# Two-layer network of gated FFNs and a three-branch mixer with LayerNorm

A Trainium2 kernel in Tile, and a series of changes to it. Each change is traced through the code, then its result is given.

The kernel streams 316 weight blocks of [128, 1024] through a `raw` pool and splits each one into a high and a low F32R half in the `ring` pool, so that every product with a weight block is three TensorE matmuls. From block `RING` on, `pump` prepares block i only after block `i - RING` has been marked by `release`, and matmuls take the halves from the dictionaries `whs` and `wls`. Each of the two layers runs an FFN, a mixer (spatial gating, gated recurrence and short convolution) and a second FFN, and each part ends in `down`, which accumulates four PSUM banks and applies LayerNorm to the two row halves `xn[0]` and `xn[1]`. The normalised rows are transposed into `xTh` and `xTl` for the next part. The framework derives the semaphores between engines from the tile accesses, and the FFN and mixer pools open and close one after another above the lasting `const`, `ring`, `raw`, `gb` and `small` pools.

## The inputs

The reference program's inputs, by name, type and shape:

~~~text
x: float32 [1, 256, 1024]
ln_g: float32 [2, 3, 1024]
ln_b: float32 [2, 3, 1024]
ffn_w_gate: float32 [2, 2, 1024, 2816]
ffn_w_up: float32 [2, 2, 1024, 2816]
ffn_w_down: float32 [2, 2, 2816, 1024]
w_in: float32 [2, 1024, 2304]
sgu_ln_g: float32 [2, 256]
sgu_ln_b: float32 [2, 256]
sgu_w: float32 [2, 4, 128, 128]
sgu_b: float32 [2, 4, 128]
sconv_w: float32 [2, 3, 256]
rg_conv_w: float32 [2, 4, 512]
rg_conv_b: float32 [2, 512]
rg_w_a: float32 [2, 8, 64, 64]
rg_b_a: float32 [2, 8, 64]
rg_w_i: float32 [2, 8, 64, 64]
rg_b_i: float32 [2, 8, 64]
rg_lambda: float32 [2, 512]
w_out: float32 [2, 1024, 1024]
~~~

## The kernel

This version passes the check below.

~~~python
import math
import numpy as np
import concourse.bass as bass
import concourse.tile as tile
from concourse import mybir
from concourse.masks import make_identity
F32 = mybir.dt.float32
F32R = mybir.dt.float32r
AF = mybir.ActivationFunctionType
ALU = mybir.AluOpType
PSUM = bass.MemoryType.PSUM
P = 128
D = 1024
S = 256
L = 2
DFF = 2816
KD = D // P
NF = DFF // P
NUNIT = DFF // 256
ALPHA = (2.0 * L) ** 0.25
EPS = 1e-5
RING = 13
RAW = 4
TAIL = 8
NA = 2
C_UV = 0
C_B = 512
C_C = 768
C_X = 1024
C_GATE = 1280
C_XR = 1792
MIX_ORDER = ("xr0", "xr1", "xr2", "xr3", "c0", "x0", "c1", "x1", "b0", "b1")
MIX_BASE = {"xr": C_XR, "c": C_C, "x": C_X, "b": C_B}
OUT_ROWS = (0, 1, 4, 5, 6, 7, 2, 3)
PW = 0
PB = 16
PBA = 20
PBI = 24
PLAM = 28
PS = 32
NPRM = 38
def ffn_units(layer, i):
    na = 0 if (layer == 0 and i == 0) else NA
    return na
def build(tc, a):
    nc = tc.nc
    V, A, G, T = nc.vector, nc.scalar, nc.gpsimd, nc.tensor
    nblk = a["w"].shape[0]
    import contextlib
    st = contextlib.ExitStack()
    ec = st.enter_context
    cpool = ec(tc.tile_pool(name="const", bufs=1))
    ring = ec(tc.tile_pool(name="ring", bufs=RING))
    rawp = ec(tc.tile_pool(name="raw", bufs=RAW))
    gbp = ec(tc.tile_pool(name="gb", bufs=1))
    small = ec(tc.tile_pool(name="small", bufs=4))
    accp = ec(tc.tile_pool(name="acc", bufs=6, space=PSUM))
    trp = ec(tc.tile_pool(name="tr", bufs=2, space=PSUM))
    ec(tc.manual_schedule())
    xTh = cpool.tile([P, KD, S], F32R, name="xTh")
    xTl = cpool.tile([P, KD, S], F32R, name="xTl")
    xn = [cpool.tile([P, D], F32, name=f"xn{h}") for h in range(2)]
    ident = cpool.tile([P, P], F32, name="ident")
    prm = cpool.tile([P, L, NPRM], F32, name="prm")
    der = cpool.tile([P, L, 16], F32, name="der")
    raws, whs, wls = {}, {}, {}
    released = [False] * nblk
    state = {"dma": 0, "prep": 0}
    def dma_next(parts=1):
        i = state["dma"]
        if i >= nblk:
            return
        state["dma"] += 1
        t = rawp.tile([P, D], F32, tag="raw", name="raw")
        w = D // parts
        for j in range(parts):
            nc.sync.dma_start(out=t[:, j * w:(j + 1) * w], in_=a["w"][i][:, j * w:(j + 1) * w])
        raws[i] = t
    def split(out_h, out_l, src):
        A.activation(out=out_h, in_=src, func=AF.Copy)
        V.tensor_tensor(out=out_l, in0=src, in1=out_h.bitcast(F32), op=ALU.subtract)
    def prep_next(parts=1):
        i = state["prep"]
        state["prep"] += 1
        wh = ring.tile([P, D], F32R, tag="wh", name="wh")
        wl = ring.tile([P, D], F32R, tag="wl", name="wl")
        t = raws.pop(i)
        w = D // parts
        for j in range(parts):
            sl = slice(j * w, (j + 1) * w)
            split(wh[:, sl], wl[:, sl], t[:, sl])
        whs[i], wls[i] = wh, wl
        dma_next()
    def pump(n=2):
        while n > 0 and state["prep"] < nblk:
            i = state["prep"]
            if i >= RING and not released[i - RING]:
                return
            prep_next()
            n -= 1
    def release(i):
        released[i] = True
        del whs[i], wls[i]
    pos = {"blk": 0}
    def take(n):
        b = pos["blk"]
        pos["blk"] += n
        return list(range(b, b + n))
    def mm_nat(acc, lh, ll, wh, wl, start, stop):
        T.matmul(out=acc, lhsT=lh, rhs=wh, start=start, stop=False)
        T.matmul(out=acc, lhsT=lh, rhs=wl, start=False, stop=False)
        T.matmul(out=acc, lhsT=ll, rhs=wh, start=False, stop=stop)
    def nat_step(acc, blks, k, h):
        i = blks[k // 2]
        o = (k % 2) * 512
        hs = slice(h * P, (h + 1) * P)
        mm_nat(acc, xTh[:, k, hs], xTl[:, k, hs], whs[i][:, o:o + 512], wls[i][:, o:o + 512],
               k == 0, k == KD - 1)
    def sub_T(out, i, step=None):
        for k in range(KD):
            ks = slice(k * P, (k + 1) * P)
            T.matmul(out=out, lhsT=whs[i][:, ks], rhs=xTh[:, k, :], start=(k == 0), stop=False)
            T.matmul(out=out, lhsT=whs[i][:, ks], rhs=xTl[:, k, :], start=False, stop=False)
            T.matmul(out=out, lhsT=wls[i][:, ks], rhs=xTh[:, k, :], start=False, stop=(k == KD - 1))
        release(i)
    def run_hooks(hooks, s):
        for fn in hooks.pop(s, ()):
            fn()
    class LN:
        def __init__(self, gb, h, accs, scale, eps, last):
            self.g, self.b = gb
            self.h, self.accs, self.scale, self.eps, self.last = h, accs, scale, eps, last
            self.st = small.tile([P, 2, 6], F32, tag="st", name="st")
            self.mv = small.tile([P, 2], F32, tag="mv", name="mv")
        def stats(self, c):
            x = xn[self.h][:, c * 512:(c + 1) * 512]
            V.scalar_tensor_tensor(out=x, in0=x, scalar=self.scale, in1=self.accs[c],
                                   op0=ALU.mult, op1=ALU.add)
            V.bn_stats(out=self.st[:, c, :], in_=x)
        def finish(self):
            mv = self.mv
            V.bn_aggr(out=mv, in_=self.st)
            rs = rstd_of(mv[:, 1:2], self.eps)
            for c in range(2):
                cs = slice(c * 512, (c + 1) * 512)
                x = xn[self.h][:, cs]
                V.scalar_tensor_tensor(out=x, in0=x, scalar=mv[:, 0:1], in1=self.g[:, cs],
                                       op0=ALU.subtract, op1=ALU.mult)
                V.scalar_tensor_tensor(out=x, in0=x, scalar=rs, in1=self.b[:, cs],
                                       op0=ALU.mult, op1=ALU.add)
                if self.last:
                    nc.sync.dma_start(out=a["out"][self.h * P:(self.h + 1) * P, cs], in_=x)
        def trans(self, c):
            t = trp.tile([P, 4, P], F32, tag="tr", name="tr")
            for k in range(4):
                kk = c * 4 + k
                T.transpose(out=t[:, k, :], in_=xn[self.h][:, kk * P:(kk + 1) * P], identity=ident)
            hs = slice(self.h * P, (self.h + 1) * P)
            split(xTh[:, c * 4:(c + 1) * 4, hs], xTl[:, c * 4:(c + 1) * 4, hs], t)
    def rstd_of(var, eps):
        ve = small.tile([P, 1], F32, tag="ve", name="ve")
        V.tensor_scalar(out=ve, in0=var, scalar1=eps, scalar2=None, op0=ALU.add)
        rs = small.tile([P, 1], F32, tag="rs", name="rs")
        G.tensor_tensor(out=rs, in0=ve, in1=mhalf, op=ALU.pow)
        return rs
    def load_gb(layer, n):
        g = gbp.tile([P, D], F32, tag="g", name="g")
        b = gbp.tile([P, D], F32, tag="b", name="b")
        G.dma_start(out=g, in_=a["ln_g"][layer, n].partition_broadcast(P))
        G.dma_start(out=b, in_=a["ln_b"][layer, n].partition_broadcast(P))
        return g, b
    def down(lh, ll, n, tail, gb, scale, eps, last, nxt):
        blks = take(n)
        accs = [[accp.tile([P, 512], F32, tag="acc", name=f"o{h}{c}") for c in range(2)] for h in range(2)]
        def mm(f, h, c):
            hs = slice(h * P, (h + 1) * P)
            cs = slice(c * 512, (c + 1) * 512)
            i = blks[f]
            mm_nat(accs[h][c], lh[:, f, hs], ll[:, f, hs], whs[i][:, cs], wls[i][:, cs], f == 0, f == n - 1)
        for f in range(n - tail):
            for h in range(2):
                for c in range(2):
                    mm(f, h, c)
            release(blks[f])
            pump()
        ln0 = LN(gb, 0, accs[0], scale, eps, last)
        for c in range(2):
            for f in range(n - tail, n):
                mm(f, 0, c)
                pump(1)
            ln0.stats(c)
        ln0.finish()
        ln1 = LN(gb, 1, accs[1], scale, eps, last)
        for j, f in enumerate(range(n - tail, n - 2)):
            for c in range(2):
                mm(f, 1, c)
            release(blks[f])
            if not last and j >= tail - 4:
                ln0.trans(j - (tail - 4))
            pump(1)
        for c in range(2):
            for f in (n - 2, n - 1):
                mm(f, 1, c)
                if c == 1:
                    release(blks[f])
            ln1.stats(c)
        ln1.finish()
        g2 = load_gb(*nxt) if nxt else None
        return ln1, g2
    def ffn(layer, i, ln_prev, gb, nxt, mid=None):
        na = ffn_units(layer, i)
        last = layer == L - 1 and i == 1
        with tc.tile_pool(name=f"f{layer}{i}", bufs=1) as hp, \
                tc.tile_pool(name=f"ft{layer}{i}", bufs=1) as tp:
            hTh = hp.tile([P, NF, S], F32R, name="hTh")
            hTl = hp.tile([P, NF, S], F32R, name="hTl")
            todo = []
            if na:
                ublk = [take(4) for _ in range(na)]
                nats = {}
                for h in range(2):
                    for u in range(na):
                        acc = accp.tile([P, 512], F32, tag="acc", name="gu")
                        for k in range(KD):
                            if h == 0 and u == na - 1 and k in (2, 4):
                                ln_prev.trans(k // 2 - 1)
                            nat_step(acc, ublk[u], k, h)
                            if h == 1 and k % 2 == 1:
                                release(ublk[u][k // 2])
                                pump()
                        th = tp.tile([P, S], F32, tag="thn", name="thn")
                        A.activation(out=th, in_=acc[:, :S], func=AF.Tanh, scale=0.5)
                        V.scalar_tensor_tensor(out=th, in0=th, scalar=1.0, in1=acc[:, :S],
                                               op0=ALU.add, op1=ALU.mult)
                        hn = tp.tile([P, S], F32, tag="hn", name="hn", bufs=2 * na)
                        V.tensor_tensor(out=hn, in0=th, in1=acc[:, S:], op=ALU.mult)
                        todo.append((u, h, hn))
                        pump()
            def hT(u, h, hn):
                t = trp.tile([P, 2, P], F32, tag="tr", name="tr")
                for j in range(2):
                    T.transpose(out=t[:, j, :], in_=hn[:, j * P:(j + 1) * P], identity=ident)
                hs = slice(h * P, (h + 1) * P)
                split(hTh[:, 2 * u:2 * u + 2, hs], hTl[:, 2 * u:2 * u + 2, hs], t)
            for u in range(na, NUNIT):
                b = take(4)
                pg = accp.tile([P, 2, S], F32, tag="acc", name="pg")
                pu = accp.tile([P, 2, S], F32, tag="acc", name="pu")
                for j in range(2):
                    sub_T(pg[:, j, :], b[j])
                    pump()
                th = tp.tile([P, 2, S], F32, tag="th", name="th")
                A.activation(out=th, in_=pg, func=AF.Tanh, scale=0.5)
                V.scalar_tensor_tensor(out=th, in0=th, scalar=1.0, in1=pg, op0=ALU.add, op1=ALU.mult)
                for _ in range(2):
                    if todo:
                        hT(*todo.pop(0))
                for j in range(2):
                    sub_T(pu[:, j, :], b[2 + j])
                    pump()
                hh = tp.tile([P, 2, S], F32, tag="hh", name="hh")
                V.tensor_tensor(out=hh, in0=th, in1=pu, op=ALU.mult)
                split(hTh[:, 2 * u:2 * u + 2, :], hTl[:, 2 * u:2 * u + 2, :], hh)
                if mid:
                    mid(u)
            return down(hTh, hTl, NF, TAIL, gb, 4.0 * ALPHA, 16.0 * EPS, last, nxt)
    def mixer(layer, ln_prev, gb, nxt):
        with tc.tile_pool(name=f"m{layer}", bufs=1) as mp, \
                tc.tile_pool(name=f"mt{layer}", bufs=2) as tp:
            wT = mp.tile([P, 4, P], F32, name="wT")
            wa = mp.tile([P, 4, P], F32, name="wa")
            wi = mp.tile([P, 4, P], F32, name="wi")
            sg = mp.tile([P, S], F32, name="sg")
            sb = mp.tile([P, S], F32, name="sb")
            bs = mp.tile([P, 4], F32, name="bs")
            G.dma_start(out=sg, in_=a["sgu_g"][layer].partition_broadcast(P))
            G.dma_start(out=sb, in_=a["sgu_b"][layer].partition_broadcast(P))
            G.dma_start(out=wT, in_=a["sgu_wT"][layer])
            G.dma_start(out=bs, in_=a["sgu_bT"][layer])
            G.dma_start(out=wa, in_=a["rg_wa"][layer])
            G.dma_start(out=wi, in_=a["rg_wi"][layer])
            for hd in range(4):
                G.affine_select(out=wT[:, hd, :], in_=wT[:, hd, :], pattern=[[1, P]],
                                compare_op=ALU.is_ge, fill=0.0, base=0, channel_multiplier=-1)
            yTh = mp.tile([P, KD, S], F32R, name="yTh")
            yTl = mp.tile([P, KD, S], F32R, name="yTl")
            un = [mp.tile([P, S], F32, name=f"un{h}") for h in range(2)]
            vn = [mp.tile([P, S], F32, name=f"vn{h}") for h in range(2)]
            gT = mp.tile([P, 4, S], F32, name="gT")
            xr = mp.tile([P, 4, S], F32, name="xr")
            ra = mp.tile([P, 4, S], F32, name="ra")
            ib = mp.tile([P, 4, S], F32, name="ib")
            e2 = mp.tile([P, 4, S], F32, name="e2")
            gn = [e2[:, 2 * h:2 * h + 2, :].rearrange("p a b -> p (a b)") for h in range(2)]
            cc = mp.tile([P, 2, S], F32, name="cc")
            cy = mp.tile([P, 2, S], F32, name="cy")
            buv, bgt = take(4), take(4)
            def pc(o):
                return prm[:, layer, o:o + 1]
            def v_norm(h):
                stt = small.tile([P, 6], F32, tag="vst", name="vst")
                mv = small.tile([P, 2], F32, tag="vmv", name="vmv")
                V.bn_stats(out=stt, in_=vn[h])
                V.bn_aggr(out=mv, in_=stt)
                rs = rstd_of(mv[:, 1:2], EPS)
                V.scalar_tensor_tensor(out=vn[h], in0=vn[h], scalar=mv[:, 0:1], in1=sg,
                                       op0=ALU.subtract, op1=ALU.mult)
                V.scalar_tensor_tensor(out=vn[h], in0=vn[h], scalar=rs, in1=sb,
                                       op0=ALU.mult, op1=ALU.add)
            for h in range(2):
                acc = accp.tile([P, 512], F32, tag="acc", name="uv")
                for k in range(KD):
                    nat_step(acc, buv, k, h)
                    if h == 1 and k % 2 == 1:
                        release(buv[k // 2])
                        pump(1)
                A.activation(out=vn[h], in_=acc[:, S:], func=AF.Gelu_apprx_tanh)
                A.activation(out=un[h], in_=acc[:, :S], func=AF.Gelu_apprx_tanh)
                acc = accp.tile([P, 512], F32, tag="acc", name="gate")
                for k in range(KD):
                    if h == 0 and k in (2, 4):
                        ln_prev.trans(k // 2 - 1)
                    nat_step(acc, bgt, k, h)
                    if h == 1 and k % 2 == 1:
                        release(bgt[k // 2])
                        pump(1)
                A.activation(out=gn[h], in_=acc, func=AF.Gelu_apprx_tanh)
                v_norm(h)
                pump(1)
            def gate_T(h):
                t = trp.tile([P, 4, P], F32, tag="tr", name="tr")
                for k in range(4):
                    T.transpose(out=t[:, k, :], in_=gn[h][:, k * P:(k + 1) * P], identity=ident)
                A.activation(out=gT[:, :, h * P:(h + 1) * P], in_=t, func=AF.Copy)
            def col(dst=None):
                acc = accp.tile([P, S], F32, tag="acc", name="col")
                sub_T(acc, take(1)[0])
                return acc
            def xr_sub(k):
                ps = col()
                y = xr[:, k, :]
                A.activation(out=y, in_=ps, func=AF.Identity, scale=pc(PW + k * 4 + 3), bias=pc(PB + k))
                for j in range(1, 4):
                    if j == 2:
                        pump(1)
                    V.scalar_tensor_tensor(out=y[:, j:], in0=ps[:, :S - j], scalar=pc(PW + k * 4 + 3 - j),
                                           in1=y[:, j:], op0=ALU.mult, op1=ALU.add)
                pump()
            def ri_sub(k):
                ps = accp.tile([P, 2, S], F32, tag="acc", name="ri")
                T.matmul(out=ps[:, 0, :], lhsT=wa[:, k, :], rhs=xr[:, k, :], start=True, stop=True)
                T.matmul(out=ps[:, 1, :], lhsT=wi[:, k, :], rhs=xr[:, k, :], start=True, stop=True)
                r, i, e = ra[:, k, :], ib[:, k, :], e2[:, k, :]
                A.activation(out=r, in_=ps[:, 0, :], func=AF.Tanh, scale=0.5, bias=der[:, layer, k:k + 1])
                A.activation(out=i, in_=ps[:, 1, :], func=AF.Tanh, scale=0.5, bias=der[:, layer, 4 + k:5 + k])
                A.activation(out=r, in_=r, func=AF.Exp, scale=der[:, layer, 8 + k:9 + k],
                             bias=der[:, layer, 8 + k:9 + k])
                A.activation(out=e, in_=r, func=AF.Square)
                V.scalar_tensor_tensor(out=i, in0=i, scalar=1.0, in1=xr[:, k, :], op0=ALU.add, op1=ALU.mult)
            def rg_scan():
                A.activation(out=e2, in_=e2, func=AF.Relu, scale=-0.25, bias=quarter)
                A.activation(out=e2, in_=e2, func=AF.Sqrt)
                for k in range(4):
                    V.tensor_tensor(out=ib[:, k, :], in0=ib[:, k, :], in1=e2[:, k, :], op=ALU.mult)
                    V.tensor_tensor_scan(out=xr[:, k, :], data0=ra[:, k, :], data1=ib[:, k, :], initial=0.0,
                                         op0=ALU.mult, op1=ALU.add)
                    V.tensor_tensor(out=ra[:, k, :], in0=xr[:, k, :], in1=gT[:, k, :], op=ALU.mult)
                    split(yTh[:, 2 + k, :], yTl[:, 2 + k, :], ra[:, k, :])
                    pump(1)
            def c_sub(k):
                ps = col()
                A.activation(out=cc[:, k, :], in_=ps, func=AF.Copy)
                pump()
            def x_sub(k):
                ps = col()
                V.tensor_tensor(out=cc[:, k, :], in0=cc[:, k, :], in1=ps, op=ALU.mult)
                y = cy[:, k, :]
                A.activation(out=y, in_=cc[:, k, :], func=AF.Copy, scale=pc(PS + k * 3 + 2))
                for j in range(1, 3):
                    V.scalar_tensor_tensor(out=y[:, j:], in0=cc[:, k, :S - j], scalar=pc(PS + k * 3 + 2 - j),
                                           in1=y[:, j:], op0=ALU.mult, op1=ALU.add)
                pump()
            def b_sub(k):
                ps = col()
                V.tensor_tensor(out=cc[:, k, :], in0=cy[:, k, :], in1=ps, op=ALU.mult)
                split(yTh[:, 6 + k, :], yTl[:, 6 + k, :], cc[:, k, :])
                pump()
            def sgu(h):
                ps = accp.tile([P, 4, 64], F32, tag="acc", name="mix")
                for hd in range(4):
                    T.matmul(out=ps[:, hd, :], lhsT=wT[:, hd, :], rhs=vn[h][:, hd * 64:(hd + 1) * 64],
                             start=True, stop=True)
                for hd in range(4):
                    A.activation(out=vn[h][:, hd * 64:(hd + 1) * 64], in_=ps[:, hd, :], func=AF.Identity,
                                 bias=bs[:, hd:hd + 1])
                V.tensor_tensor(out=un[h], in0=un[h], in1=vn[h], op=ALU.mult)
            def ya_T(h):
                t = trp.tile([P, 2, P], F32, tag="tr", name="tr")
                for j in range(2):
                    T.transpose(out=t[:, j, :], in_=un[h][:, j * P:(j + 1) * P], identity=ident)
                hs = slice(h * P, (h + 1) * P)
                split(yTh[:, 0:2, hs], yTl[:, 0:2, hs], t)
            xr_sub(0)
            xr_sub(1)
            gate_T(0)
            gate_T(1)
            xr_sub(2)
            ri_sub(0)
            xr_sub(3)
            ri_sub(1)
            c_sub(0)
            ri_sub(2)
            x_sub(0)
            ri_sub(3)
            c_sub(1)
            sgu(0)
            sgu(1)
            rg_scan()
            x_sub(1)
            ya_T(0)
            ya_T(1)
            b_sub(0)
            b_sub(1)
            return down(yTh, yTl, KD, KD, gb, ALPHA, EPS, False, nxt)
    with tc.tile_pool(name="x0", bufs=1) as x0:
        x0t = x0.tile([P, KD, S], F32, name="x0t")
        for j in range(4):
            nc.sync.dma_start(out=x0t[:, 2 * j:2 * j + 2, :], in_=a["xT"][:, 2 * j:2 * j + 2, :])
            if j == 0:
                dma_next(parts=2)
        for _ in range(RAW - 1):
            dma_next()
        G.memset(ident, 0.0)
        make_identity(nc, ident)
        mhalf = cpool.tile([P, 1], F32, name="mhalf")
        G.memset(mhalf, -0.5)
        quarter = cpool.tile([P, 1], F32, name="quarter")
        G.memset(quarter, 0.25)
        for j in range(4):
            ks = slice(2 * j, 2 * j + 2)
            split(xTh[:, ks, :], xTl[:, ks, :], x0t[:, ks, :])
            if j == 0:
                prep_next(parts=2)
        G.dma_start(out=prm, in_=a["prm"])
        for h in range(2):
            G.dma_start(out=xn[h], in_=a["x"][h * P:(h + 1) * P, :])
        gb = load_gb(0, 0)
    def derive(u):
        if u != 3:
            return
        for l in range(L):
            V.tensor_scalar(out=der[:, l, 0:8], in0=prm[:, l, PBA:PBA + 8], scalar1=0.5, scalar2=None,
                            op0=ALU.mult)
            z = prm[:, l, PLAM:PLAM + 4]
            sp = [small.tile([P, 4], F32, tag=f"sp{n}", name=f"sp{n}", bufs=1) for n in range(6)]
            m, e, s, s2, q, w = sp
            V.tensor_scalar(out=m, in0=z, scalar1=-1.0, scalar2=None, op0=ALU.mult)
            V.tensor_tensor(out=e, in0=m, in1=z, op=ALU.min)
            A.activation(out=e, in_=e, func=AF.Exp)
            V.tensor_scalar(out=w, in0=e, scalar1=2.0, scalar2=None, op0=ALU.add)
            V.reciprocal(out=w, in_=w)
            V.tensor_tensor(out=s, in0=e, in1=w, op=ALU.mult)
            V.tensor_tensor(out=s2, in0=s, in1=s, op=ALU.mult)
            V.tensor_scalar(out=q, in0=s2, scalar1=1.0 / 17, scalar2=1.0 / 15, op0=ALU.mult, op1=ALU.add)
            for n in (13, 11, 9, 7, 5, 3, 1):
                V.tensor_tensor(out=q, in0=q, in1=s2, op=ALU.mult)
                V.tensor_scalar(out=q, in0=q, scalar1=1.0 / n, scalar2=None, op0=ALU.add)
            V.tensor_tensor(out=q, in0=q, in1=s, op=ALU.mult)
            V.tensor_scalar(out=m, in0=m, scalar1=0.0, scalar2=-4.0, op0=ALU.max, op1=ALU.mult)
            V.scalar_tensor_tensor(out=der[:, l, 8:12], in0=q, scalar=-8.0, in1=m, op0=ALU.mult, op1=ALU.add)
    pump(RING)
    ln = None
    for layer in range(L):
        ln, gb = ffn(layer, 0, ln, gb, (layer, 1), derive if layer == 0 else None)
        ln, gb = mixer(layer, ln, gb, (layer, 2))
        ln, gb = ffn(layer, 1, ln, gb, (layer + 1, 0) if layer + 1 < L else None)
    st.close()
def pack_weights(w_gate, w_up, w_down, w_in, w_out):
    blocks = []
    def nat(w):
        blocks.append(w.reshape(4, 2, P, 512).transpose(0, 2, 1, 3).reshape(4, P, D))
    def sub(w):
        blocks.append(w.reshape(KD, P, P).transpose(1, 0, 2).reshape(1, P, D))
    def ffn(l, i):
        for u in range(NUNIT):
            c = slice(256 * u, 256 * u + 256)
            if u < ffn_units(l, i):
                nat(np.concatenate([w_gate[l, i][:, c], w_up[l, i][:, c]], axis=1))
            else:
                for w in (w_gate, w_up):
                    for j in range(2):
                        sub(w[l, i][:, 256 * u + 128 * j:256 * u + 128 * j + 128])
        blocks.append(w_down[l, i].reshape(NF, P, D))
    for l in range(L):
        ffn(l, 0)
        nat(w_in[l][:, C_UV:C_UV + 512])
        nat(w_in[l][:, C_GATE:C_GATE + 512])
        for n in MIX_ORDER:
            c = MIX_BASE[n[:-1]] + 128 * int(n[-1])
            sub(w_in[l][:, c:c + 128])
        blocks.append(w_out[l].reshape(KD, P, D)[list(OUT_ROWS)])
        ffn(l, 1)
    return np.ascontiguousarray(np.concatenate(blocks))
def kernel(**inputs):
    import concourse.bacc as bacc
    from concourse.bass_utils import run_bass_kernel_spmd
    v = {k: np.ascontiguousarray(x) for k, x in inputs.items()}
    x = v["x"].reshape(S, D)
    def diag(w):
        o = np.zeros((L, P, 4, P), w.dtype)
        for h in range(8):
            s = slice(64 * (h % 2), 64 * (h % 2) + 64)
            o[:, s, h // 2, s] = w[:, h]
        return o
    def chan(w, n):
        return np.moveaxis(w.reshape(*w.shape[:-1], n, P), -1, -2)
    prm = np.concatenate([
        np.moveaxis(chan(v["rg_conv_w"], 4), 1, 3).reshape(L, P, 16),
        chan(v["rg_conv_b"], 4),
        chan(v["rg_b_a"].reshape(L, 512), 4),
        chan(v["rg_b_i"].reshape(L, 512), 4),
        chan(v["rg_lambda"], 4),
        np.moveaxis(chan(v["sconv_w"], 2), 1, 3).reshape(L, P, 6),
    ], axis=2)
    arrays = {
        "w": pack_weights(v["ffn_w_gate"], v["ffn_w_up"], v["ffn_w_down"], v["w_in"], v["w_out"]),
        "x": x,
        "xT": np.ascontiguousarray(x.T.reshape(KD, P, S).transpose(1, 0, 2)),
        "ln_g": v["ln_g"],
        "ln_b": v["ln_b"],
        "sgu_g": v["sgu_ln_g"],
        "sgu_b": v["sgu_ln_b"],
        "sgu_wT": np.ascontiguousarray(v["sgu_w"].transpose(0, 3, 1, 2)),
        "sgu_bT": np.ascontiguousarray(v["sgu_b"].transpose(0, 2, 1)),
        "rg_wa": diag(v["rg_w_a"]),
        "rg_wi": diag(v["rg_w_i"]),
        "prm": np.ascontiguousarray(prm.transpose(1, 0, 2)),
    }
    nc = bacc.Bacc("TRN2", target_bir_lowering=False, num_devices=1)
    aps = {n: nc.dram_tensor(n, x_.shape, mybir.dt.from_np(x_.dtype), kind="ExternalInput").ap()
           for n, x_ in arrays.items()}
    aps["out"] = nc.dram_tensor("out", (S, D), F32, kind="ExternalOutput").ap()
    with tile.TileContext(nc) as tc:
        build(tc, aps)
    r = run_bass_kernel_spmd(nc, [arrays], core_ids=[0])
    return r.results[0]["out"].reshape(1, S, D)
~~~

## The check

Each version is built for the chip and then run in the instruction-level simulator with its race detector on. The run must end, and the outputs must be finite and agree with the reference within bounds. A version can fail by a data race (a PSUM bank conflict among them), a semaphore race, a deadlock, NaN or inf, wrong values, a read of memory that it has not written, or a refusal by the build. The simulator fills memory that was never written with NaN and refuses most reads of bytes that still belong to an earlier tile. Tile gives a tile its slot at its first write; tiles of one tag take their slots in the order in which the code first writes them, while other ready work may be reordered; a deadlock over slots is found when the kernel is built.

## Change 1, to the kernel above

~~~diff
--- before.py
+++ after.py
@@ -19,7 +19,7 @@
 NUNIT = DFF // 256
 ALPHA = (2.0 * L) ** 0.25
 EPS = 1e-5
-RING = 13
+RING = 11
 RAW = 4
 TAIL = 8
 NA = 2
@@ -190,20 +190,17 @@
                 pump(1)
             ln0.stats(c)
         ln0.finish()
-        ln1 = LN(gb, 1, accs[1], scale, eps, last)
-        for j, f in enumerate(range(n - tail, n - 2)):
+        for j, f in enumerate(range(n - tail, n)):
             for c in range(2):
                 mm(f, 1, c)
             release(blks[f])
-            if not last and j >= tail - 4:
-                ln0.trans(j - (tail - 4))
+            if not last and j == tail - 3:
+                ln0.trans(0)
+                ln0.trans(1)
             pump(1)
-        for c in range(2):
-            for f in (n - 2, n - 1):
-                mm(f, 1, c)
-                if c == 1:
-                    release(blks[f])
-            ln1.stats(c)
+        ln1 = LN(gb, 1, accs[1], scale, eps, last)
+        ln1.stats(0)
+        ln1.stats(1)
         ln1.finish()
         g2 = load_gb(*nxt) if nxt else None
         return ln1, g2
@@ -211,7 +208,7 @@
         na = ffn_units(layer, i)
         last = layer == L - 1 and i == 1
         with tc.tile_pool(name=f"f{layer}{i}", bufs=1) as hp, \
-                tc.tile_pool(name=f"ft{layer}{i}", bufs=1) as tp:
+                tc.tile_pool(name=f"ft{layer}{i}", bufs=2) as tp:
             hTh = hp.tile([P, NF, S], F32R, name="hTh")
             hTl = hp.tile([P, NF, S], F32R, name="hTl")
             todo = []
@@ -222,8 +219,9 @@
                     for u in range(na):
                         acc = accp.tile([P, 512], F32, tag="acc", name="gu")
                         for k in range(KD):
-                            if h == 0 and u == na - 1 and k in (2, 4):
-                                ln_prev.trans(k // 2 - 1)
+                            if h == 0 and u == na - 1 and k == 5:
+                                ln_prev.trans(0)
+                                ln_prev.trans(1)
                             nat_step(acc, ublk[u], k, h)
                             if h == 1 and k % 2 == 1:
                                 release(ublk[u][k // 2])
@@ -286,12 +284,12 @@
             yTl = mp.tile([P, KD, S], F32R, name="yTl")
             un = [mp.tile([P, S], F32, name=f"un{h}") for h in range(2)]
             vn = [mp.tile([P, S], F32, name=f"vn{h}") for h in range(2)]
+            gn = [mp.tile([P, 512], F32, name=f"gn{h}") for h in range(2)]
             gT = mp.tile([P, 4, S], F32, name="gT")
             xr = mp.tile([P, 4, S], F32, name="xr")
             ra = mp.tile([P, 4, S], F32, name="ra")
             ib = mp.tile([P, 4, S], F32, name="ib")
             e2 = mp.tile([P, 4, S], F32, name="e2")
-            gn = [e2[:, 2 * h:2 * h + 2, :].rearrange("p a b -> p (a b)") for h in range(2)]
             cc = mp.tile([P, 2, S], F32, name="cc")
             cy = mp.tile([P, 2, S], F32, name="cy")
             buv, bgt = take(4), take(4)
@@ -318,8 +316,9 @@
                 A.activation(out=un[h], in_=acc[:, :S], func=AF.Gelu_apprx_tanh)
                 acc = accp.tile([P, 512], F32, tag="acc", name="gate")
                 for k in range(KD):
-                    if h == 0 and k in (2, 4):
-                        ln_prev.trans(k // 2 - 1)
+                    if h == 0 and k == 5:
+                        ln_prev.trans(0)
+                        ln_prev.trans(1)
                     nat_step(acc, bgt, k, h)
                     if h == 1 and k % 2 == 1:
                         release(bgt[k // 2])
@@ -375,7 +374,7 @@
                 ps = col()
                 V.tensor_tensor(out=cc[:, k, :], in0=cc[:, k, :], in1=ps, op=ALU.mult)
                 y = cy[:, k, :]
-                A.activation(out=y, in_=cc[:, k, :], func=AF.Copy, scale=pc(PS + k * 3 + 2))
+                V.tensor_scalar(out=y, in0=cc[:, k, :], scalar1=pc(PS + k * 3 + 2), scalar2=None, op0=ALU.mult)
                 for j in range(1, 3):
                     V.scalar_tensor_tensor(out=y[:, j:], in0=cc[:, k, :S - j], scalar=pc(PS + k * 3 + 2 - j),
                                            in1=y[:, j:], op0=ALU.mult, op1=ALU.add)
@@ -391,9 +390,9 @@
                     T.matmul(out=ps[:, hd, :], lhsT=wT[:, hd, :], rhs=vn[h][:, hd * 64:(hd + 1) * 64],
                              start=True, stop=True)
                 for hd in range(4):
-                    A.activation(out=vn[h][:, hd * 64:(hd + 1) * 64], in_=ps[:, hd, :], func=AF.Identity,
-                                 bias=bs[:, hd:hd + 1])
-                V.tensor_tensor(out=un[h], in0=un[h], in1=vn[h], op=ALU.mult)
+                    u = un[h][:, hd * 64:(hd + 1) * 64]
+                    V.scalar_tensor_tensor(out=u, in0=ps[:, hd, :], scalar=bs[:, hd:hd + 1], in1=u,
+                                           op0=ALU.add, op1=ALU.mult)
             def ya_T(h):
                 t = trp.tile([P, 2, P], F32, tag="tr", name="tr")
                 for j in range(2):
@@ -403,9 +402,9 @@
             xr_sub(0)
             xr_sub(1)
             gate_T(0)
-            gate_T(1)
             xr_sub(2)
             ri_sub(0)
+            gate_T(1)
             xr_sub(3)
             ri_sub(1)
             c_sub(0)
~~~

The ring shrinks to 11 slots, `ft` pools get two buffers, `down`'s second-half tail and the `trans` calls are regrouped, `gn` gets its own tiles, `gate_T(1)` moves after `ri_sub(0)`, and the scaling in `x_sub` and the bias addition in `sgu` go to VectorE. Two things are to be checked: whether every block in `whs` is prepared before use with `RING` at 11, and whether `xTh`/`xTl` hold `ln0`'s and `ln_prev`'s columns before their readers.

`prep_next(parts=2)` and `pump(RING)` prepare blocks 0 to 10. Block i may follow once `released[i - RING]` is set, which happens after block i - 11's last matmul is issued. Releases run in block order and each is followed by a `pump` of at least 1, so the 11 blocks after the last release are prepared. The longest stretches without a release hold 8 blocks: `TAIL`, `KD` in the mixer's `down`, `buv` plus `bgt`, and two `ublk` units. Eight is within 11, so each lookup in `whs` succeeds.

`ln0.trans(0)` and `ln0.trans(1)` follow `ln0.finish()` and write columns 0:128 while `down` takes its activations from `lh` and `ll`, which are `hTh` and `hTl` or `yTh` and `yTl`. The next part's h = 0 steps read only 0:128. `ln_prev.trans` at `k == 5` fills 128:256 before any h = 1 step or `sub_T` reads it, and tracked dependencies enforce this.

`gn` no longer shares bytes with `e2`, so `ri_sub(0)` may write `e2` before `gate_T(1)` reads `gn[1]`. Space also suffices. `ring` takes 88 KiB and the lasting pools with it about 138; the largest addition is 44 KiB of `hTh`/`hTl` plus 14 of `ft`, giving 196 of 208.

Verdict: it passes the check.

Result: the version passed the check.

## Change 2, to the kernel above

~~~diff
--- before.py
+++ after.py
@@ -286,12 +286,12 @@
             yTl = mp.tile([P, KD, S], F32R, name="yTl")
             un = [mp.tile([P, S], F32, name=f"un{h}") for h in range(2)]
             vn = [mp.tile([P, S], F32, name=f"vn{h}") for h in range(2)]
+            gn = [mp.tile([P, 512], F32, name=f"gn{h}") for h in range(2)]
             gT = mp.tile([P, 4, S], F32, name="gT")
             xr = mp.tile([P, 4, S], F32, name="xr")
             ra = mp.tile([P, 4, S], F32, name="ra")
             ib = mp.tile([P, 4, S], F32, name="ib")
             e2 = mp.tile([P, 4, S], F32, name="e2")
-            gn = [e2[:, 2 * h:2 * h + 2, :].rearrange("p a b -> p (a b)") for h in range(2)]
             cc = mp.tile([P, 2, S], F32, name="cc")
             cy = mp.tile([P, 2, S], F32, name="cy")
             buv, bgt = take(4), take(4)
~~~

The two `gn` buffers become tiles of their own in the mixer's `mp` pool, where they had been views of `e2`. Two things are to be checked: whether the `mp` tiles fit in SBUF beside the `const`, `ring`, `raw`, `gb` and `small` pools, and whether `gate_T` reads in each `gn[h]` exactly what the gate activation wrote.

Five SBUF pools stay open to the end. `xTh`, `xTl`, `xn` and `ident` take 8 + 8 + 8 + 0.5 KiB per partition, `ring` takes 13 × 8 = 104, `raw` 4 × 4 = 16 and `gb` 8, which is 152.5 KiB before `prm`, `der` and `small`. The Trainium skill's page "SBUF — State Buffer" gives about 208 KiB usable, so at most 55.5 KiB is left.

In `mp`, `wT`, `wa` and `wi` take 6 KiB, `sg` and `sb` 2, `yTh` and `yTl` 16, `un` and `vn` 4, the five tiles `gT`, `xr`, `ra`, `ib`, `e2` 20, and `cc` with `cy` 4. That is 52 KiB plus `bs`. The two new `gn` tiles of [128, 512] F32 add 4, so the pool needs more than 56 KiB.

For `gate_T`, `A.activation(out=gn[h], in_=acc, func=AF.Gelu_apprx_tanh)` fills all 512 columns and the four transposes read them, so the data flow holds. The first FFN's 48 KiB fits, and layer 0's mixer pool is the first that cannot be placed.

Verdict: the build refuses it.

Result: the version was refused by the build.

~~~text
ValueError: Not enough space for pool "m0" with 56.03125 kb per partition, max_allocated=0 in MemoryType.SB. There was 53.78125 kb per partition left
  Pool allocated at kernel.py:268
  line 544, in kernel: build(tc, aps)
  line 477, in build: st.close()
~~~

## Change 3, on top of change 1

~~~diff
--- before.py
+++ after.py
@@ -338,10 +338,9 @@
             def xr_sub(k):
                 ps = col()
                 y = xr[:, k, :]
-                A.activation(out=y, in_=ps, func=AF.Identity, scale=pc(PW + k * 4 + 3), bias=pc(PB + k))
+                V.tensor_scalar(out=y, in0=ps, scalar1=pc(PW + k * 4 + 3), scalar2=pc(PB + k),
+                                op0=ALU.mult, op1=ALU.add)
                 for j in range(1, 4):
-                    if j == 2:
-                        pump(1)
                     V.scalar_tensor_tensor(out=y[:, j:], in0=ps[:, :S - j], scalar=pc(PW + k * 4 + 3 - j),
                                            in1=y[:, j:], op0=ALU.mult, op1=ALU.add)
                 pump()
@@ -354,11 +353,11 @@
                 A.activation(out=i, in_=ps[:, 1, :], func=AF.Tanh, scale=0.5, bias=der[:, layer, 4 + k:5 + k])
                 A.activation(out=r, in_=r, func=AF.Exp, scale=der[:, layer, 8 + k:9 + k],
                              bias=der[:, layer, 8 + k:9 + k])
-                A.activation(out=e, in_=r, func=AF.Square)
+                V.tensor_scalar(out=r, in0=r, scalar1=1.0, scalar2=None, op0=ALU.min)
+                G.tensor_tensor(out=e, in0=r, in1=r, op=ALU.mult)
                 V.scalar_tensor_tensor(out=i, in0=i, scalar=1.0, in1=xr[:, k, :], op0=ALU.add, op1=ALU.mult)
             def rg_scan():
-                A.activation(out=e2, in_=e2, func=AF.Relu, scale=-0.25, bias=quarter)
-                A.activation(out=e2, in_=e2, func=AF.Sqrt)
+                A.activation(out=e2, in_=e2, func=AF.Sqrt, scale=-0.25, bias=quarter)
                 for k in range(4):
                     V.tensor_tensor(out=ib[:, k, :], in0=ib[:, k, :], in1=e2[:, k, :], op=ALU.mult)
                     V.tensor_tensor_scan(out=xr[:, k, :], data0=ra[:, k, :], data1=ib[:, k, :], initial=0.0,
~~~

The first convolution tap in `xr_sub` moves to VectorE without its inner `pump(1)`, and `ri_sub` clamps `r` and squares it on GpSimd, with the Relu before the Sqrt in `rg_scan` removed. Two things are to be checked: whether the argument of the Sqrt over `e2` is never negative, and whether the remaining `pump` calls prepare each block in `whs` before `sub_T` reads it.

`V.tensor_scalar(out=r, in0=r, scalar1=1.0, scalar2=None, op0=ALU.min)` rewrites the Exp result in place, so r lies between 0 and 1. GpSimd then writes `e` as r times r, and a product of two values up to 1 rounds to at most 1. In `rg_scan` ScalarE forms `-0.25 * e2 + 0.25` as one fused multiply-add; a quarter of e is at most 0.25, so the argument is 0 or above. All four `ri_sub` calls precede `rg_scan`, so each slice of `e2` is written, and tracked dependencies link ScalarE, VectorE, GpSimd and ScalarE again.

Count blocks from the mixer's first as 0. `down` ends with one `pump(1)` per release, leaving 0 to 10 prepared. The h = 1 passes release 8 blocks and pump once for each, reaching 18. The ten column blocks are 8 to 17, all present before `xr_sub(0)`. Every column call still ends in `pump()`, good for two against one release, so after `b_sub(1)` blocks 18 to 28 are ready. The mixer's `down` needs 18 to 25, and `sub_T` always finds its block.

Verdict: it passes the check.

Result: the version passed the check.

## Change 4, on top of change 3

~~~diff
--- before.py
+++ after.py
@@ -19,7 +19,7 @@
 NUNIT = DFF // 256
 ALPHA = (2.0 * L) ** 0.25
 EPS = 1e-5
-RING = 11
+RING = 13
 RAW = 4
 TAIL = 8
 NA = 2
~~~

The constant `RING` rises from 11 to 13, so the `ring` pool holds two more slots for each of `wh` and `wl`. Two things are to be checked: whether `pump` and `release` keep each slot's next write behind its last reader at the new depth, and whether the `ring` pool fits in SBUF together with the FFN's `f`/`ft` pools and the mixer's `mp` pool.

From block 13 on, `prep_next` for block i takes over the ring slots of block i - 13, and `pump` calls it only when `released[i - RING]` is true. `release` runs after the old block's last matmul is issued, so each slot's new write comes after all its readers in the code, and tracked dependencies hold it there. The reuse order is sound at depth 13.

`ring` now takes 13 × 8 = 104 KiB per partition. With `xTh`, `xTl`, `xn` and `ident` at 24.5, `raw` at 16 and `gb` at 8, the lasting pools hold 152.5 KiB before their small tiles. Of the 208 KiB that the Trainium skill's page "SBUF — State Buffer" calls usable, at most 55.5 remain; the small tiles, padded, bring this to about 53.9.

The first FFN needs 44 for `hTh`/`hTl` and 8 for `th` and `hh` in two buffers: 52, which fits. The mixer holds 52 KiB of other tiles, 4 of `gn` and `bs`, above 56, and cannot be placed. The second FFN's 44 + 14 would not fit either, but `mixer(0, ...)` opens before it.

Verdict: the build refuses it.

Result: the version was refused by the build.

~~~text
ValueError: Not enough space for pool "m0" with 56.03125 kb per partition, max_allocated=0 in MemoryType.SB. There was 53.78125 kb per partition left
  Pool allocated at kernel.py:266
  line 542, in kernel: build(tc, aps)
  line 475, in build: st.close()
~~~

## Change 5, on top of change 3

~~~diff
--- before.py
+++ after.py
@@ -389,9 +389,9 @@
                     T.matmul(out=ps[:, hd, :], lhsT=wT[:, hd, :], rhs=vn[h][:, hd * 64:(hd + 1) * 64],
                              start=True, stop=True)
                 for hd in range(4):
-                    u = un[h][:, hd * 64:(hd + 1) * 64]
-                    V.scalar_tensor_tensor(out=u, in0=ps[:, hd, :], scalar=bs[:, hd:hd + 1], in1=u,
-                                           op0=ALU.add, op1=ALU.mult)
+                    A.activation(out=vn[h][:, hd * 64:(hd + 1) * 64], in_=ps[:, hd, :], func=AF.Identity,
+                                 bias=bs[:, hd:hd + 1])
+                V.tensor_tensor(out=un[h], in0=un[h], in1=vn[h], op=ALU.mult)
             def ya_T(h):
                 t = trp.tile([P, 2, P], F32, tag="tr", name="tr")
                 for j in range(2):
@@ -401,9 +401,9 @@
             xr_sub(0)
             xr_sub(1)
             gate_T(0)
+            gate_T(1)
             xr_sub(2)
             ri_sub(0)
-            gate_T(1)
             xr_sub(3)
             ri_sub(1)
             c_sub(0)
~~~

In `sgu` the bias is added by ScalarE into `vn[h]` and one VectorE multiply into `un[h]` follows, and `gate_T(1)` is called directly after `gate_T(0)`. Two things are to be checked: whether all four matmuls have read `vn[h]` before the activations overwrite it, and whether `gn[1]` is complete and a `tr` slot free when `gate_T(1)` runs.

In `sgu`, matmul hd reads `vn[h][:, hd * 64:(hd + 1) * 64]` and writes `ps[:, hd, :]`; activation hd reads that same `ps[:, hd, :]` and writes the same 64 columns of `vn[h]`. All four matmuls are issued before the first activation. Activation hd needs matmul hd's output, and the other matmuls read other columns, so no operand is replaced before it is read. The four slices of `ps` are 1 KiB in one bank, and each holds a single `start=True, stop=True` matmul, so no partial sum is open. The multiply into `un[h]` reads `vn[h]` after all four writes.

`gn[1]` is its own tile, written whole by the gate activation of the h = 1 pass, before `xr_sub(0)`; the transposes in `gate_T(1)` depend on that write. `trp` has 2 slots. The two `ln_prev.trans` tiles come first, then `gate_T(0)` and `gate_T(1)` take over their slots once the two `split` calls have read them. Those splits depend on work issued earlier (the transposes, the LayerNorm before them and the previous readers of `xTh` and `xTl`), so no wait points forward and a slot comes free.

Verdict: it passes the check.

Result: the version passed the check.

## Change 6, to the kernel above

~~~diff
--- before.py
+++ after.py
@@ -339,10 +339,9 @@
             def xr_sub(k):
                 ps = col()
                 y = xr[:, k, :]
-                A.activation(out=y, in_=ps, func=AF.Identity, scale=pc(PW + k * 4 + 3), bias=pc(PB + k))
+                V.tensor_scalar(out=y, in0=ps, scalar1=pc(PW + k * 4 + 3), scalar2=pc(PB + k),
+                                op0=ALU.mult, op1=ALU.add)
                 for j in range(1, 4):
-                    if j == 2:
-                        pump(1)
                     V.scalar_tensor_tensor(out=y[:, j:], in0=ps[:, :S - j], scalar=pc(PW + k * 4 + 3 - j),
                                            in1=y[:, j:], op0=ALU.mult, op1=ALU.add)
                 pump()
@@ -355,11 +354,11 @@
                 A.activation(out=i, in_=ps[:, 1, :], func=AF.Tanh, scale=0.5, bias=der[:, layer, 4 + k:5 + k])
                 A.activation(out=r, in_=r, func=AF.Exp, scale=der[:, layer, 8 + k:9 + k],
                              bias=der[:, layer, 8 + k:9 + k])
-                A.activation(out=e, in_=r, func=AF.Square)
+                V.tensor_scalar(out=r, in0=r, scalar1=1.0, scalar2=None, op0=ALU.min)
+                G.tensor_tensor(out=e, in0=r, in1=r, op=ALU.mult)
                 V.scalar_tensor_tensor(out=i, in0=i, scalar=1.0, in1=xr[:, k, :], op0=ALU.add, op1=ALU.mult)
             def rg_scan():
-                A.activation(out=e2, in_=e2, func=AF.Relu, scale=-0.25, bias=quarter)
-                A.activation(out=e2, in_=e2, func=AF.Sqrt)
+                A.activation(out=e2, in_=e2, func=AF.Sqrt, scale=-0.25, bias=quarter)
                 for k in range(4):
                     V.tensor_tensor(out=ib[:, k, :], in0=ib[:, k, :], in1=e2[:, k, :], op=ALU.mult)
                     V.tensor_tensor_scan(out=xr[:, k, :], data0=ra[:, k, :], data1=ib[:, k, :], initial=0.0,
~~~

The first tap in `xr_sub` moves to VectorE without its inner `pump(1)`, `ri_sub` clamps `r` and squares it on GpSimd, and `rg_scan` takes the Sqrt without a preceding Relu. Two things are to be checked: whether `gate_T` has read `gn`, a view of `e2`, before GpSimd writes `e`, and whether the Sqrt's argument `0.25 - 0.25 * e2` is never negative.

`gn[0]` is `e2[:, 0:2, :]` and `gn[1]` is `e2[:, 2:4, :]`. The calls run `gate_T(0)`, `gate_T(1)`, `xr_sub(2)`, `ri_sub(0)`, so all eight transposes that read `gn` are issued before `G.tensor_tensor(out=e, in0=r, in1=r, op=ALU.mult)` first writes a slice. The view addresses the bytes of the tile `e2`, so the write-after-read is tracked and GpSimd waits for TensorE's reads. Its operands `r` and `e` are both in SBUF, which GpSimd can reach.

VectorE's `ALU.min` with 1.0 leaves r between 0 and 1, since Exp gives nothing below 0. The fp32 square is then at most 1. `A.activation(out=e2, in_=e2, func=AF.Sqrt, scale=-0.25, bias=quarter)` adds 0.25 to a product no lower than -0.25, so the argument is never negative. All four slices are written before `rg_scan`.

Without the inner `pump(1)`, each `xr_sub` still releases one block and ends in `pump()`, good for two. Before `xr_sub(0)` the mixer's blocks through index 20 are prepared, and its columns use 8 to 17.

Verdict: it passes the check.

Result: the version passed the check.

## Change 7, on top of change 1

~~~diff
--- before.py
+++ after.py
@@ -19,7 +19,7 @@
 NUNIT = DFF // 256
 ALPHA = (2.0 * L) ** 0.25
 EPS = 1e-5
-RING = 11
+RING = 13
 RAW = 4
 TAIL = 8
 NA = 2
@@ -284,12 +284,12 @@
             yTl = mp.tile([P, KD, S], F32R, name="yTl")
             un = [mp.tile([P, S], F32, name=f"un{h}") for h in range(2)]
             vn = [mp.tile([P, S], F32, name=f"vn{h}") for h in range(2)]
-            gn = [mp.tile([P, 512], F32, name=f"gn{h}") for h in range(2)]
             gT = mp.tile([P, 4, S], F32, name="gT")
             xr = mp.tile([P, 4, S], F32, name="xr")
             ra = mp.tile([P, 4, S], F32, name="ra")
             ib = mp.tile([P, 4, S], F32, name="ib")
             e2 = mp.tile([P, 4, S], F32, name="e2")
+            gn = [e2[:, 2 * h:2 * h + 2, :].rearrange("p a b -> p (a b)") for h in range(2)]
             cc = mp.tile([P, 2, S], F32, name="cc")
             cy = mp.tile([P, 2, S], F32, name="cy")
             buv, bgt = take(4), take(4)
@@ -390,9 +390,9 @@
                     T.matmul(out=ps[:, hd, :], lhsT=wT[:, hd, :], rhs=vn[h][:, hd * 64:(hd + 1) * 64],
                              start=True, stop=True)
                 for hd in range(4):
-                    u = un[h][:, hd * 64:(hd + 1) * 64]
-                    V.scalar_tensor_tensor(out=u, in0=ps[:, hd, :], scalar=bs[:, hd:hd + 1], in1=u,
-                                           op0=ALU.add, op1=ALU.mult)
+                    A.activation(out=vn[h][:, hd * 64:(hd + 1) * 64], in_=ps[:, hd, :], func=AF.Identity,
+                                 bias=bs[:, hd:hd + 1])
+                V.tensor_tensor(out=un[h], in0=un[h], in1=vn[h], op=ALU.mult)
             def ya_T(h):
                 t = trp.tile([P, 2, P], F32, tag="tr", name="tr")
                 for j in range(2):
@@ -402,9 +402,9 @@
             xr_sub(0)
             xr_sub(1)
             gate_T(0)
+            gate_T(1)
             xr_sub(2)
             ri_sub(0)
-            gate_T(1)
             xr_sub(3)
             ri_sub(1)
             c_sub(0)
~~~

`RING` returns to 13, `gn` becomes views of `e2` again, `sgu` goes back to ScalarE bias plus one multiply, and `gate_T(1)` precedes `ri_sub(0)`. Two things are to be checked: whether both `gate_T` calls have read `gn` before `ri_sub` writes `e2`, and whether the `ring` pool and the FFN's `f` and `ft` pools, the latter with `bufs=2`, fit in SBUF together with the others.

`gn[0]` covers `e2[:, 0:2, :]` and `gn[1]` covers `e2[:, 2:4, :]`. `gate_T(0)` and `gate_T(1)` are both called before `ri_sub(0)`, whose `A.activation(out=e, in_=r, func=AF.Square)` is the first new write to `e2`. The transposes that read the same bytes of `e2` come earlier in the code, so each `ri_sub` write is held behind them and the gate values are read intact.

`ring` is 13 × 8 = 104 KiB per partition. With `xTh`, `xTl`, `xn` and `ident` at 24.5, `raw` at 16 and `gb` at 8, and 208 KiB usable by the Trainium skill's page "SBUF — State Buffer", at most 55.5 KiB remains, about 53.9 after the small tiles. The first FFN has `na` = 0 and needs 44 + 8 = 52. The mixer, with `gn` inside `e2`, needs 52 plus `bs`. Both fit.

`ffn(0, 1)` has `na` = 2. `hTh` and `hTl` take 44, leaving under 11.5. Its `ft` pool asks for `thn` 2 × 1, `hn` 4 × 1, `th` 2 × 2 and `hh` 2 × 2, which is 14 KiB. That pool cannot be placed.

Verdict: the build refuses it.

Result: the version was refused by the build.

~~~text
ValueError: Not enough space for pool "ft01" with 14 kb per partition, max_allocated=0 in MemoryType.SB. There was 9.78125 kb per partition left
  Pool allocated at kernel.py:211
  line 543, in kernel: build(tc, aps)
  line 476, in build: st.close()
~~~
